# A change to a kernel

A Trainium2 kernel in raw Bass. Each change is traced through the code before it is run; then its result is given, and at the end why.

## The inputs

From the reference program:

~~~python
D_MODEL = 1024
BATCH = 1
SEQ = 256
DEPTH = 1
N_ATTN_HEADS = 8
HEAD_DIM = 64
ATTN_WIDTH = N_ATTN_HEADS * HEAD_DIM
N_RG_BLOCKS = 8
RG_WIDTH = 512
RG_BLOCK = RG_WIDTH // N_RG_BLOCKS
MIX_WIDTH = ATTN_WIDTH + RG_WIDTH
IN_COLS = 3 * ATTN_WIDTH + 2 * RG_WIDTH
DILATED_PATTERNS = ((128, 1), (512, 4), (2048, 16))
BAND_BLOCK = 64
ROPE_THETA = 10000.0
CONV_WIDTH = 4
CONV_PAD_LEFT = 2
CONV_PAD_RIGHT = 1
RG_C = 8.0
N_MEM = 256
N_CROSS_HEADS = 4
CROSS_HEAD_DIM = 128
CROSS_WIDTH = N_CROSS_HEADS * CROSS_HEAD_DIM
D_FF = 4 * D_MODEL
NORM_EPS = 1e-6
NEG_BIG = -1e30
DEPTH_2 = 2
N_BRANCH = 4
BRANCH_WIDTH = 256
MLA_HEADS = 4
MLA_Q_LORA = 384
MLA_KV_LORA = 128
MLA_NOPE = 64
MLA_ROPE = 32
MLA_V = 64
FNET_GROUPS = 4
FNET_GROUP_DIM = 64
DIFF_HEADS = 4
DIFF_HEAD_DIM = 32
HGRN_HEADS = 4
HGRN_KEY_DIM = 64
HGRN_VAL_DIM = 64
HGRN_CHUNK = 64
D_FF_2 = -(-8 * D_MODEL // (3 * 256)) * 256
Q_BLOCK = 128
EPS = 1e-6
IN_TOTAL = sum(IN_WIDTHS)
_drawn_inputs = setup_inputs
def setup_inputs(seed=0):
    out = dict(first_inputs(seed))
    for name, value in second_inputs(seed + 1).items():
        if name != "x":
            out[name + "_2"] = value
    return out
def setup_inputs(seed=0):
    import zlib
    import numpy as np
    out = dict(_drawn_inputs(seed))
    spreads = {}
    factors = {'rg_a_b': 8.0,
     'rg_x_b': 8.0,
     'norm_cross_g': 8.0,
     'norm_mem_g': 4.862,
     'mla_g_qa_2': 8.0,
     'mla_g_kva_2': 8.0,
     'mla_g_qn_2': 8.0,
     'mla_g_kn_2': 8.0,
     'diff_g_qn_2': 8.0,
     'diff_g_kn_2': 8.0,
     'diff_lk2_2': 3.487,
     'diff_g_sub_2': 8.0,
     'hgrn_g_on_2': 7.758,
     'ln_ffn_2': 3.156}
    for name, (base, spread) in spreads.items():
        noise = np.random.default_rng([zlib.crc32(name.encode()), seed]).standard_normal(out[name].shape)
        drawn = base * np.exp(spread * noise) if base else spread * noise
        out[name] = jnp.asarray(drawn.astype(out[name].dtype))
    for name, factor in factors.items():
        out[name] = (out[name] * factor).astype(out[name].dtype)
    return out
~~~

## The kernel

This version passes the check below. Parts that the changes do not touch are left out, as marked.

~~~python
from contextlib import ExitStack
import numpy as np
import concourse.bass as bass
from concourse import mybir
ALU = mybir.AluOpType
ACT = mybir.ActivationFunctionType
F32 = mybir.dt.float32
F32R = mybir.dt.float32r
BF16 = mybir.dt.bfloat16
I32 = mybir.dt.int32
AX_X = mybir.AxisListType.X
P = 128
D = 1024
S = 256
TT = S // P
KT = D // P
L2 = 2
EPS = 1e-6
PIECE = 2048
RING = 3
SPLITS = 2
BANK = 32
SLOT = PIECE + BANK
FEATURE = ("u", "y", "q", "k", "ck", "cq", "a", "f", "e", "up", "gu", "gate")
RG_C = 8.0
LEVELS = (128, 64, 32, 16, 8, 4, 2, 1)
MASKED = (32, 16, 8, 4, 2, 1, 0)
N_PIECES_1 = 54
N_PIECES_2 = 69
NP = N_PIECES_1 + L2 * N_PIECES_2
LAMBDA_INIT = [0.8 - 0.6 * float(np.exp(-0.3 * l)) for l in range(L2)]
RSQRT_MAGIC = 0x5F3759DF
TWO_PI_HI = 6.28125
TWO_PI_MID = 0.0019350051879882812
TWO_PI_LO = 2.0 * np.pi - TWO_PI_HI - TWO_PI_MID
ROUND = 1.5 * 2.0 ** 23
C_IDENT = 0
C_FREQ = C_IDENT + P
C_LOGC = C_FREQ + 1
C_COS = C_LOGC + TT * S
C_SIN = C_COS + TT * 16
C_DFTD = C_SIN + TT * 16 + 1
C_DFTC = C_DFTD + 2 * P
C_DFTS = C_DFTC + TT * S
C_MASK = C_DFTS + TT * S
C_SIZE = C_MASK + len(MASKED) * P
LOADED = ("norm_mix_g", "norm_mem_g")
GAINS = ("norm_mix_g", "norm_cross_g", "norm_mem_g", "norm_mlp_g", "ln_mix_0", "ln_mix_1", "ln_ffn_0", "ln_ffn_1", "norm_final_g")
V_GAIN = 0
V_CONVW = V_GAIN + len(GAINS) * KT
V_CONVB = V_CONVW + 16
V_RGB = V_CONVB + 4
V_LAM = V_RGB + 16
V_QA = V_LAM + 8
V_LB = V_QA + 4 * L2
V_ZG = V_LB + 4 * L2
V_SIZE = V_ZG + 2 * L2
R_FINAL = 0
R_LAYER = D
R_QN, R_DQN, R_SUB, R_ON, R_LQ = 0, 192, 256, 320, 384
R_PER = 512
R_SIZE = R_LAYER + L2 * R_PER
A_HID_HI, A_HID_LO = 0, 8192
A_PROD = 16384
A_RG_R, A_RG_I, A_RG_T, A_RG_A = 0, 2048, 4096, 6144
A_XT = 0
A_Q1 = 8192
A_K1 = A_Q1 + 1024
A_V1 = A_K1 + 1024
A_CQ = A_K1
A_CO = A_Q1
A_U = A_V1 + 1024
UPAD = S + 3
A_UC = A_U + 4 * UPAD + 4
A_YG = A_UC + 1024
A_RGW = A_YG + 1024
A_ROPE = A_RGW + 16 * P
A_CK = A_ROPE
A_CV = A_ROPE + 1024
A_SC1 = A_ROPE + 2048
A_GATE = 0
A_VC = 4096
A_SG = A_VC + 1024
A_HO = A_SG + 512
A_DO = A_HO + 512
A_HQ = A_DO + 512
A_KK = A_HQ + 1024
A_E = A_KK + 1024
A_F = A_E + 4 * (S + 1)
A_ZB = A_F + 1024
A_DT = A_ZB + 1024
A_SC = A_DT + 1024
A_VM = A_SC + 6 * 512
A_ZA = A_VM + 512
A_CT = A_ZA + 1024
A_Z = A_CT + 1024
A_QKT = A_Z + 1536
A_ST = A_ZA
A_X = A_ST + 2048
A_KL = A_ZB
A_QL = A_SC
A_SCR = A_SC + 2048
A_KR = 0
A_LK = A_GATE + 3072
A_FK = A_X + 2048
ARENA = A_QKT + 2048
assert A_FK + 1024 <= ARENA and A_SC1 + 6 * 512 <= ARENA
def attention_plan():
    heads = [("dil", h, 1) for h in range(8)] + [("cross", h, 1) for h in range(4)]
    for l in range(L2):
        heads += [(f"mla{l}", h, 1) for h in range(4)]
        heads += [(f"diff{l}", h, 2) for h in range(4)]
    plan, unit = {}, 0
    for n, (phase, h, k) in enumerate(heads):
        plan[phase, h] = (n, unit, k)
        unit += k
    return heads, plan
HEADS, ATT = attention_plan()
EVEN = {n: sum(1 for m in HEADS[:n + 1] if m[0][:3] in ("dil", "mla") and m[1] % 2 == 0) for n in range(len(HEADS))}
HEAD_OF_UNIT = [(phase, h) for phase, h, k in HEADS for _ in range(k)]
def build(nc, x_d, mem_d, xt_d, memt_d, pos_d, const_d, vec_d, row_d, rgw_d, pieces_d, out_d):
    with ExitStack() as ctx:
        def sb(name, shape, dt=F32):
            return ctx.enter_context(nc.sbuf_tensor(name, shape, dt))
        def sem(name):
            return ctx.enter_context(nc.semaphore(name))
# ... lines 127 to 129 left out
        sb("between_operands", [P, 44])
        ring = sb("ring", [P, RING, PIECE])
        sb("weights", [P, 2 * SPLITS * SLOT + 2 * BANK])
        weights0 = nc.sbuf_base - 4 * (2 * SPLITS * SLOT + 2 * BANK)
        w_hi = nc.alloc_sbuf_tensor_at("w_hi", [P, SPLITS * SLOT + BANK], F32R, offset=weights0)
        w_lo = nc.alloc_sbuf_tensor_at("w_lo", [P, SPLITS * SLOT + BANK], F32R, offset=weights0 + 4 * SPLITS * SLOT)
        h = sb("h", [P, TT, D])
        xs = sb("xs", [P, TT, D])
        oT = sb("oT", [P, KT, S])
        W = sb("W", [P, ARENA])
# ... lines 140 to 145 left out
        vec = sb("vec", [P, V_SIZE])
        row = sb("row", [P, R_SIZE])
        junk = sb("junk", [P, D], BF16)
        stat = sb("stat", [P, 512])
        rrow = sb("rrow", [P, S])
        psum = [ctx.enter_context(nc.psum_tensor(f"bank{b}", [P, 512], F32)) for b in range(8)]
        def at(off, *dims):
            n = int(np.prod(dims))
            v = W[:, off:off + n]
            if len(dims) == 1:
                return v
            names = "abcd"[:len(dims)]
            return v.rearrange(f"p ({' '.join(names)}) -> p {' '.join(names)}", **dict(zip(names[1:], dims[1:])))
# ... lines 159 to 170 left out
        def col(name, n):
            if name not in cols:
                at0 = sum(k for _, k in cols.values())
                assert at0 + n <= 512, at0
                cols[name] = (at0, n)
            at0, n = cols[name]
            return stat[:, at0:at0 + n]
# ... lines 178 to 196 left out
        s_weight_high, s_weight_low = sem("weights_high"), sem("weights_low")
# ... lines 198 to 212 left out
        s_max, s_exp, s_prob = sem("max_ready"), sem("exp_ready"), sem("prob_ready")
        s_conv, s_rec = sem("conv_ready"), sem("rec_ready")
        s_rg_exponent, s_rg_tanh_exp, s_rg_square, s_rg_root = sem("rg_exponent"), sem("rg_tanh_exp"), sem("rg_square"), sem("rg_root")
        s_softplus_in = sem("softplus_in")
        s_softplus_exp = sem("softplus_exp")
        s_angles, s_trig, s_rope = sem("angles_ready"), sem("cos_sin_ready"), sem("rope_done")
        s_even, s_read = sem("even_value_done"), sem("piece_read")
        s_token_side = sem("token_side_ready")
        s_bound_in, s_bound_exp, s_bounds, s_f, s_log_f, s_hgrn_k = (sem(n) for n in ("lb_in", "lb_exp", "lb_ready", "f_ready", "log_f_ready", "hgrn_k_ready"))
        s_keys, s_log_k, s_cleared = sem("keys_of_forget"), sem("log_key_ready"), sem("level_keys_cleared")
        s_decay_log, s_decay, s_query, s_key = (sem(n) for n in ("decay_log", "decay", "level_queries", "level_keys"))
        s_lambda_in, s_lambda_exp = sem("lambda_in"), sem("lambda_exp")
        s_merged = sem("merged_ready")
        s_pads_zeroed = sem("pads_zeroed")
        s_h_normed, s_out = sem("h_normed"), sem("out_stored")
        def wait_filled(eng, name):
            b, use = jobs[name]
            eng.wait_ge(filled[b], use + 1)
            return psum[b]
        def wait_drained(eng, name):
            b, use = jobs[name]
            eng.wait_ge(drained[b], use + 1)
        def drains(ins, name):
            ins.then_inc(drained[jobs[name][0]], 1)
        def raw(p):
            return ring[:, p % RING, :]
        def loads_of(p):
            return 16 * (p // RING + (p % RING != 0))
        def wait_read(eng, p):
            if isinstance(last_job[p], int):
                eng.wait_ge(s_read, last_job[p])
            else:
                wait_filled(eng, last_job[p])
        steps = []
        split = []
        split_of = {}
        def piece(n=PIECE, form=None):
            nonlocal pieces
            if n:
                split_of[pieces] = len(split)
                split.append((pieces, n, form if pieces else None))
            pieces += 1
            return pieces - 1
        pieces = 0
        def proj(name, l=None, js=range(2), n=PIECE):
            return [("proj", name, l, j, piece(n, "feat" if name in FEATURE else "tok")) for j in js]
        def half_of(w, q, half):
            _, n, form = split[q]
            c0 = half * (n // 2 + BANK) if form == "feat" else half * n // 2 + BANK * (q % SPLITS) * (n == PIECE)
            c0 += SLOT * (q % SPLITS)
            return w[:, c0:c0 + n // 2]
        def whole(w, q):
            _, n, form = split[q]
            c0 = SLOT * (q % SPLITS)
            if form == "feat":
                return w[:, c0:c0 + n + 2 * BANK].rearrange("p (a c) -> p a c", a=2)[:, :, 0:n // 2]
            c0 += BANK * (q % SPLITS) * (n == PIECE)
            return w[:, c0:c0 + n].rearrange("p (a c) -> p a c", a=2)
        def token_weights(w, q, k):
            c0 = (SLOT + BANK) * (q % SPLITS)
            return w[:, c0:c0 + PIECE].rearrange("p (k c) -> p k c", k=k)
        def wait_low(eng, q):
            eng.wait_ge(s_weight_low, q + 1)
        def attend(heads, filler=(), first=0, long=False):
            filler, count = list(filler), len(heads)
            for i in range(count + 3):
                turn = [("turn", *heads[i - 2])] if 2 <= i <= count + 1 else []
                if i < count:
                    steps.append(("score", *heads[i]))
                if long:
                    steps.extend(turn)
                if 1 <= i <= count:
                    steps.append(("prob", *heads[i - 1]))
                late = []
                if filler and i >= first:
                    now = filler.pop(0)
                    if None in now:
                        now, late = now[:now.index(None)], now[now.index(None) + 1:]
                    steps.extend(now)
                if not long:
                    steps.extend(turn)
                if 3 <= i:
                    steps.append(("value", *heads[i - 3]))
                steps.extend(late)
            for more in filler:
                steps.extend(more)
        steps.append(("setup",))
        steps.append(("norm", "norm_mix_g"))
        u, y, q, k, v = (proj(name) for name in ("u", "y", "q", "k", "v"))
        steps += [u[0], ("high", y[0][-1]), ("low", y[0][-1]), ("memscale", "norm_mix_g"), u[1], ("high", y[1][-1]), ("uscale",), ("low", y[1][-1]), ("conv", 0)]
        steps += [y[0], ("high", q[0][-1]), ("low", q[0][-1]), ("conv", 1), y[1], ("high", q[1][-1]), ("low", q[1][-1]), ("angles",), ("gelu",)]
        steps += [("trig",), ("high", k[0][-1]), ("rggate", 0), q[0], q[1], ("high", k[1][-1]), ("rggate", 1)]
        (ck0, ck1), (cv0,), wouts, (cq0, cq1), (cv1,) = proj("ck"), proj("cv", js=(0,)), proj("wout", js=range(4)), proj("cq"), proj("cv", js=(1,))
        co = proj("co")
        pe, act, dve = (lambda step, engine=engine: (engine, step) for engine in ("PE", "ACT", "DVE"))
        dil, cross = (lambda kind, hd, phase=phase: (kind, phase, hd) for phase in ("dil", "cross"))
        steps += [dve(("norm", "norm_mem_g")), pe(k[0]), ("low", k[1][-1]), ("rgA", 0, v[0][-1]), ("rgI",), pe(k[1]), dve(k[0]),
                  ("low", v[0][-1]), ("rgB", 0), act(("norm", "norm_mem_g")), pe(v[0]), ("high", v[1][-1]), dve(k[1]), ("rgA", 1, None), ("low", v[1][-1]),
                  pe(dil("score", 0)), ("memlow", 0), ("high", ck0[-1]), pe(dil("score", 2)), dve(dil("score", 0)), ("rgB", 1), act(dil("score", 0)),
                  pe(v[1]), ("low", ck0[-1]), act(v[0]), ("rgS",), ("memlow", 1), dve(dil("score", 1)), pe(ck0), ("high", ck1[-1]), ("rgC", 0),
                  act(dil("score", 1)), ("low", ck1[-1]), act(v[1]), ("memsq",), dve(dil("score", 2)), pe(ck1), dve(dil("prob", 0)),
                  dve(dil("score", 3)), ("high", cv0[-1]), dve(dil("prob", 1)), ("rgC", 1), act(dil("prob", 0)), act(dil("prob", 1)),
                  act(dil("score", 2)), pe(dil("turn", 0)), ("low", cv0[-1]), pe(dil("score", 4)), act(dil("score", 3)), act(dil("turn", 0)),
                  dve(dil("prob", 2)), pe(dil("turn", 1)), dve(dil("prob", 3)), act(dil("prob", 2)), dve(dil("score", 4)), pe(dil("score", 6)),
                  act(dil("turn", 1)), dve(dil("score", 5)), act(dil("score", 4)), pe(dil("value", 0)), act(dil("prob", 3)), dve(dil("prob", 4)),
# ... lines 318 to 338 left out
        steps.append(("norm", "norm_mlp_g"))
        ups = proj("up", js=range(16))
        steps += [*ups[:4], ("params",), *ups[4:]]
        steps += proj("down", js=range(16))
        assert pieces == N_PIECES_1
        for l in range(L2):
            steps.append(("norm", f"ln_mix_{l}"))
            a, (f0,), (kr,), (f1,) = proj("a", l), proj("f", l, (0,)), proj("kr", l, (0,), KT * 32 + 96), proj("f", l, (1,))
            b, c, e, (hg,) = proj("b", l), proj("c", l), proj("e", l), proj("hg", l, (0,))
            gates = [("gate", l, g, half, piece(form="feat")) for g in range(4) for half in range(2)]
            steps += [a[0], ("high", f0[-1]), ("low", f0[-1]), ("layerstat", l), a[1], f0, ("finalscale", l)]
            steps += [kr, ("high", b[0][-1]), ("lora", l), ("low", b[0][-1]), dve(f1), ("znorm", l, 0), pe(f1), act(f1), ("high", b[1][-1]), ("low", b[1][-1]), ("forget", l, 0), ("znorm", l, 1)]
# ... lines 351 to 357 left out
            steps += pairs("decay", 0)
            steps.append(("merge", l, 0, piece(0)))
            steps += pairs("query", 0) + pairs("decay", 1)
            steps.append(("merge", l, 1, piece(0)))
            steps += pairs("query", 1)
            steps.append(("diffout", l))
            gates = [("gate", l, g, half, piece(form="feat")) for g in range(4, 7) for half in range(2)]
            third = ("merge", l, 2, piece(0))
            gates += [("gate", l, 7, half, piece(form="feat")) for half in range(2)]
            for i in range(len(LEVELS) + 1):
                if i < 7:
# ... lines 369 to 382 left out
                elif i == 6:
                    steps.append(third)
            fourth = ("merge", l, 3, piece(0))
            wouts = proj("wout", l, range(4))
            steps += [("low", gates[7][-1]), ("hval", l), gates[6], ("low", wouts[0][-1]), gates[7], act(("hout", l)), fourth, *wouts]
            steps.append(("norm", f"ln_ffn_{l}"))
            steps += proj("gu", l, range(22))
            steps += proj("wd", l, range(11))
        assert pieces == NP, pieces
        norms = list(LOADED) + [s[1] for s in steps if s[0] == "norm" and s[1] not in LOADED]
        kr_piece = [s[-1] for s in steps if s[:2] == ("proj", "kr")]
        plain_steps = [s[1] if s[0] in ("PE", "ACT", "DVE") else s for s in steps]
        piece_after = {s[1]: next(t[-1] for t in plain_steps[i:] if t[0] == "proj") for i, s in enumerate(plain_steps) if s[0] == "norm"}
        stats = ["norm_mix_g", "norm_mem_g"] + [n for s in steps if s[0] == "norm" and s[1] not in LOADED
                                                for n in (["final"] if s[1] == "ln_mix_0" else []) + [s[1]]]
        rs_of = {n: i + 1 - (i > stats.index("final")) for i, n in enumerate(stats)}
        side_order = [(l, what) for l in range(L2) for what in ("z", "b", "do", "ho")]
        def norm_input(name):
            def drained_by(job):
                b, use = jobs[job]
                return drained[b], use + 1
# ... lines 404 to 411 left out
            if name in ("final", "ln_mix_1"):
                tag = "down" if name == "final" else "wd0"
                return [(c, tt, 512 * c, 512, *drained_by(f"{tag}.{tt}{c}")) for tt in range(TT) for c in range(2)]
            tag = {"norm_cross_g": "wout", "ln_ffn_0": "wout0", "ln_ffn_1": "wout1"}[name]
            return [(j, tt, 256 * j, 256, *drained_by(f"{tag}.{j}" + "b" * (tag != "wout" and j == 0 and tt == 1))) for j in range(4) for tt in range(TT)]
        def job_of(name, l, j):
            return f"{name}{'' if l is None else l}.{j}"
        def product_of(name, l, j):
            return j if name == "up" else 16 + 11 * l + j // 2
        block = ctx.enter_context(nc.Block())
        @block.tensor
        def _(pe):
            rot = {"g": 0, "m": 0}
            banks = {"g": (0, 1, 2), "m": (3, 4, 5, 6, 7)}
            def fill(name, group):
                if isinstance(group, int):
                    b = group
                else:
                    b = banks[group][rot[group] % len(banks[group])]
                    rot[group] += 1
                if uses[b]:
                    pe.wait_ge(drained[b], uses[b])
                jobs[name] = (b, uses[b])
                uses[b] += 1
                return psum[b]
            def full(ins, name):
                ins.then_inc(filled[jobs[name][0]], 1)
            reads = 0
            def loaded(p):
                pe.wait_ge(piece_loaded[p % RING], loads_of(p))
                return raw(p)
            def mm(out, lhsT, rhs, first, last):
                return nc.tensor.matmul(out, lhsT, rhs, start=first, stop=last)
            def first_gemm(job, p):
                opened = (fill(job, "g"), fill(job + "b", "m"))
                hi, lo = (w[:, 0:PIECE].rearrange("p (k c) -> p k c", k=KT) for w in (w_hi, w_lo))
                for kh in range(2):
                    pe.wait_ge(s_weight_high, kh + 1)
# ... lines 450 to 465 left out
                last_job[p] = job + "b"
            def gemm(job, group, p, form, n=256, parts=None, ks=None, x_hi=x_hi, x_lo=x_lo, between=None, apart=False):
                q = split_of[p]
                bank = fill(job, group)
# ... lines 470 to 473 left out
                def product(half, k, w, x, first, last):
                    lhsT, rhs = (w[k][:, half * P:(half + 1) * P], x[:, k, :]) if form == "feat" else (x[:, k, half * P:(half + 1) * P], w[k])
                    return mm((bank, second)[half][:, half * 256:half * 256 + n], lhsT, rhs, first, last)
                if apart:
# ... lines 478 to 527 left out
            def rstd_row(before):
                pe.wait_ge(s_rs, rs_of[before])
                rs = col("rs." + before, TT)
                bank = fill(f"{before}.rstd", "m")
                for tt in range(TT):
                    ins = mm(bank[:, tt * P:(tt + 1) * P], rs[:, tt:tt + 1].broadcast_to([P, P]), ident, True, True)
                full(ins, f"{before}.rstd")
            def plain(name, group, src, w, kts, n, p=None):
                for tt in range(TT):
                    bank = fill(f"{name}.{tt}", group)
                    for i, k in enumerate(kts):
                        ins = mm(bank[:, 0:n], src[:, k, tt * P:(tt + 1) * P], w[:, i, :], i == 0, i == len(kts) - 1)
                    full(ins, f"{name}.{tt}")
                if p is not None:
                    last_job[p] = f"{name}.{TT - 1}"
            def turns(name, src, tiles, group="m"):
                for j in range(0, tiles, 2):
                    job = f"{name}.{j // 2}"
                    bank = fill(job, group)
                    for jj in range(min(2, tiles - j)):
                        for tt in range(TT):
                            piece = src(j + jj, tt)
                            ins = nc.tensor.transpose(bank[0:piece.shape[1], jj * S + tt * P:jj * S + (tt + 1) * P], piece, ident)
                    full(ins, job)
            def score_operands(phase, hd, j):
# ... lines 553 to 566 left out
            def scores(group):
                opened = [(fill(f"score{a}", "m"), score_operands(phase, head, j), f"score{a}") for a, phase, head, j in group]
                for qt in range(TT):
                    for f in range(len(opened[0][1])):
                        for bank, ops, name in opened:
                            lhs, rhs = ops[f]
                            ins = mm(bank[:, qt * S:(qt + 1) * S], lhs(qt), rhs, f == 0, f == len(ops) - 1)
                            if qt == TT - 1 and f == len(ops) - 1:
                                full(ins, name)
            for step in steps:
# ... lines 577 to 587 left out
                elif kind == "norm" and step[1] not in LOADED:
                    name = step[1]
                    for j in range(KT // 2):
                        for _, tt, c0, n, s_in, value in norm_input("final" if name == "ln_mix_0" else name):
                            if c0 < 256 * (j + 1) and c0 + n > 256 * j:
                                pe.wait_ge(s_in, value)
                        turns(f"{name}.{j}", lambda k, tt: h[:, tt, (2 * j + k) * P:(2 * j + k + 1) * P], 2)
                elif kind == "proj":
                    _, name, l, j, p = step
                    job = job_of(name, l, j)
# ... lines 598 to 602 left out
                        def parts(k):
                            if k % 2:
                                return None
                            i = k // 2
                            if before in LOADED:
                                return ((s_norm_high, s_norm_high_dve)[i % 2], 2 + i // 2 + 1), (s_norm_low, 4 * LOADED.index(before) + i + 1)
                            high = s_norm_all, 4 * (norms.index(before) - len(LOADED)) + i + 1
                            b, use = jobs[f"{before}.{i}.0"]
                            return high, (drained[b], use + 1)
                    elif name == "wout" and j == 0 and l is None:
                        ks = (0, 1, 4, 5, 6, 7, 2, 3)
                        def parts(k):
                            if k > 4:
                                return None
                            if k == 4:
                                return (s_mix_high, mixes.index("rec") + 1), (s_mix_low, 1)
                            b, use = jobs[f"value.dil{k}"]
                            return (s_mix_high, mixes.index(k) + 1), (drained[b], use + 1)
                    elif name == "wout" and j == 0:
                        def parts(k):
                            if k % 2:
                                return None
                            return (s_merged_high, 4 * l + k // 2 + 1), (s_merged_low, 4 * l + k // 2 + 1)
                    if (name, j) == ("y", 0):
                        def between():
                            rstd_row("norm_mix_g")
                    elif (name, j) == ("cq", 1):
                        def between():
                            for n in ("cq.0", "ck.0", "ck.1"):
                                wait_drained(pe, n)
                            scores([(ATT["cross", n][1], "cross", n, 0) for n in range(2)])
                    if (name, j) == ("u", 0):
                        first_gemm(job, p)
                    elif name in ("q", "k", "u", "y", "cq", "a", "e", "f"):
                        gemm(job, "g", p, "feat", parts=parts, between=between)
                    elif name == "ck":
                        gemm(job, "g", p, "feat", parts=parts, x_hi=mem_hi, x_lo=mem_lo)
                    elif name == "cv":
                        gemm(job, "g", p, "tok", x_hi=mem_hi, x_lo=mem_lo)
                    elif name in ("v", "wout", "b", "c", "hg"):
                        gemm(job, "g", p, "tok", parts=parts, ks=ks, apart=(name, j) == ("wout", 0) and l is not None)
                    elif name in ("up", "gu"):
                        gemm(job, "m", p, "feat", parts=parts, between=between)
                    elif name == "co":
                        q = split_of[p]
# ... lines 648 to 663 left out
                    elif name == "kr":
# ... lines 665 to 668 left out
                        for i, (w, x) in enumerate(((w_hi, x_hi), (w_hi, x_lo), (w_lo, x_hi))):
                            for k in range(KT):
                                ins = mm(bank[:, 0:S], w[:, SLOT * (q % SPLITS) + 32 * k:SLOT * (q % SPLITS) + 32 * k + P], x[:, k, :], i == k == 0, i == 2 and k == KT - 1)
                        full(ins, job)
                        sq = at(A_ZA, 4, S)
# ... lines 674 to 679 left out
                        full(ins, f"ss{l}")
                    elif name in ("down", "wd"):
                        tag = job_of(name, l, "")
                        count = 16 if name == "down" else 11
                        q = split_of[p]
                        hi, lo = (token_weights(w, q, 2) for w in (w_hi, w_lo))
                        if j == 0:
                            oldest = banks["m"][rot["m"] % len(banks["m"])]
                            rot["m"] += 1
                            acc = {(tt, c): fill(f"{tag}{tt}{c}", (oldest, 0, 1, 2)[2 * tt + c]) for tt in range(TT) for c in range(2)}
                        pe.wait_ge(s_hidden_low, (j if name == "down" else product_of("gu", l, 2 * j)) + 1)
                        pe.wait_ge(s_weight_high, 2 * (q + 1))
                        passes = ((hi, hid_hi), (hi, hid_lo), (lo, hid_hi))
                        def accumulate(tt, c, i):
                            w, x = passes[i]
                            for k in range(2):
                                ins = mm(acc[tt, c][:, :], x[:, 2 * j + k, tt * P:(tt + 1) * P], w[:, k, 512 * c:512 * c + 512],
                                         i == j == k == 0, i == 2 and k == 1 and j == count - 1)
                            return ins
# ... lines 699 to 854 left out
                elif kind == "gate":
                    _, l, g, half, p = step
                    def hout():
                        pe.wait_ge(s_token_side, side_order.index((l, "ho")) + 1)
                        ho = at(A_HO, TT, 256)
                        turns(f"hout{l}", lambda k, tt: ho[:, tt, k * P:(k + 1) * P], 2)
                    gemm(f"gate{l}.{g}{half}", "g", p, "feat", between=hout if (g, half) == (7, 1) else None)
                elif kind == "merge":
                    _, l, br, p = step
# ... lines 864 to 873 left out
                    for j in range(4):
                        job = f"merge{l}.{br}{j}"
                        bank = fill(job, "g")
                        for jj in range(2):
                            for k in range(2):
                                c0 = (2 * j + jj) * P
                                ins = mm(bank[:, jj * S:(jj + 1) * S], w[:, k, c0:c0 + P], oT[:, 2 * br + k, :], k == 0, k == 1)
                        full(ins, job)
                    last_job[p] = job
# ... lines 883 to 917 left out
        def _(sp):
            def load_piece(p):
                if p >= RING:
                    old = p - RING
                    if old in split_of:
                        wait_low(sp, split_of[old])
                    if old not in split_of or split[split_of[old]][1] < PIECE:
                        wait_read(sp, old)
                sp.dma_start(raw(p), pieces_d[p]).then_inc(piece_loaded[p % RING], 16)
            for half in range(2):
                for j in (2 * half, 2 * half + 1):
                    sp.dma_start(x_t[:, 2 * j:2 * j + 2, :], xt_d[:, 512 * j:512 * j + 512].rearrange("p (k t) -> p k t", k=2)).then_inc(s_xt[j], 16)
                cut = slice(half * PIECE // 2, (half + 1) * PIECE // 2)
                sp.dma_start(ring[:, 0, cut], pieces_d[0][:, cut]).then_inc(s_first_loaded[half], 16)
            load_piece(1)
# ... lines 933 to 937 left out
            for p in range(RING, NP):
# ... lines 939 to 947 left out
                elif p == RING + 16:
                    sp.dma_start(row[:], row_d).then_inc(s_row, 16)
            for c in range(2):
                for tt in range(TT):
# ... lines 952 to 956 left out
        def _(pool):
            n_link = 0
            def link(ins):
                nonlocal n_link
                n_link += 1
                ins.then_inc(pool_link, 1)
                pool.wait_ge(pool_link, n_link)
# ... lines 964 to 983 left out
            def rope_tables(l):
                cos, sin = (const[:, c:c + TT * 16].rearrange("p (a d) -> p a d", a=TT)[:, :, None, :].broadcast_to([P, TT, 2, 16])
                            for c in (C_COS, C_SIN))
                for which, (r0, n) in enumerate(((R_QN, 96), (R_DQN, 32))):
                    r0 += R_LAYER + l * R_PER
                    g = row[:, r0:r0 + 2 * n].rearrange("p (a d) -> p a d", a=2)[:, None, :, n - 32:n].broadcast_to([P, TT, 2, 32])
                    tc, ts = (rope_t[:, which, i, :].rearrange("p (a b d) -> p a b d", a=TT, b=2) for i in range(2))
                    nc.gpsimd.tensor_tensor(tc[:, :, :, 0:16], g[:, :, :, 0:16], cos, ALU.mult)
# ... lines 992 to 1019 left out
        def _(act):
            n_link = 0
            def link(ins):
                nonlocal n_link
                n_link += 1
                ins.then_inc(act_link, 1)
                act.wait_ge(act_link, n_link)
            def copy(out, in_, scale=1.0):
                return nc.scalar.activation(out, in_, ACT.Copy, scale=scale)
            def bank2(bank):
                return bank[:].rearrange("p (a t) -> p a t", a=2)
            done = 0
            def split_ahead(p, ahead=1):
                nonlocal done
                while done < min(split_of[p] + 1 + ahead, len(split)):
                    q, (pp, n, _) = done, split[done]
                    done += 1
                    if pp:
                        act.wait_ge(piece_loaded[pp % RING], loads_of(pp))
                    if q >= SPLITS:
                        wait_read(act, split[q - SPLITS][0])
                    for half in range(2):
                        cut = slice(half * n // 2, (half + 1) * n // 2)
                        copy(half_of(w_hi, q, half), raw(pp)[:, cut]).then_inc(s_weight_high, 1)
# ... lines 1044 to 1048 left out
            def squares(name, parts):
                inputs = norm_input(name)
                src = mem_tok if name == "norm_mem_g" else xs if name == "ln_mix_0" else h
                ss = col("ss." + name, 4 * TT)
                for i, (part, tt, c0, n, s_in, value) in enumerate(inputs):
                    if part in parts:
                        act.wait_ge(s_in, value)
                        ins = nc.scalar.activation(junk[:, 0:n], src[:, tt, c0:c0 + n], ACT.Square, accum_out=ss[:, TT * part + tt:TT * part + tt + 1])
                        if i < len(inputs) - 1:
                            link(ins)
                        else:
                            ins.then_inc(s_sumsq, 1)
            def gate_tanh():
                while scaled_gates:
                    l, g, half = scaled_gates.pop()
                    k = (4 * g + 2 * half) % 16
                    gate = at(A_GATE, 16, S)[:, k:k + 2, :]
                    wait_drained(act, f"gate{l}.{g}{half}")
                    nc.scalar.activation(gate, gate, ACT.Tanh, scale=0.5).then_inc(s_gate, 1)
            for step in steps:
# ... lines 1069 to 1073 left out
                kind = step[0]
                p = step[-1] if kind in ("proj", "gate") else None
                if kind == "high":
                    split_ahead(step[1], 0)
# ... lines 1078 to 1081 left out
                if kind in ("norm", "memscale", "memsq", "layerstat"):
                    name = {"memsq": "norm_mem_g", "layerstat": "ln_mix_0"}.get(kind) or step[1]
                    if kind == "norm":
# ... lines 1085 to 1093 left out
                        for j in (0, 2):
                            if name == "norm_mix_g":
# ... lines 1096 to 1098 left out
                                half = j // 2
                                cut = slice(half * PIECE // 2, (half + 1) * PIECE // 2)
                                ins.then_inc(s_norm_high, 1)
                                act.wait_ge(s_first_loaded[half], 16)
# ... lines 1103 to 1149 left out
                elif kind == "prob" and step[1] == "dil":
# ... lines 1151 to 1154 left out
                    copy(p0[:, 1, :], p0[:, 1, :], rs[:, 1:2]).then_inc(s_prob, 1)
                elif kind == "proj":
                    _, name, l, j, _ = step
                    job = job_of(name, l, j)
# ... lines 1159 to 1164 left out
                    def high_part(m):
                        wait_drained(act, f"up.{m}" if m < 16 else f"gu{(m - 16) // 11}.{(m - 16) % 11 * 2 + 1}")
                        k = 2 * (m if m < 16 else (m - 16) % 11)
                        copy(hid_hi[:, k:k + 2, :], product[:, m % 2, :].rearrange("p (a t) -> p a t", a=2)).then_inc(s_hidden_high, 1)
# ... lines 1169 to 1207 left out
                    elif name == "up" or name == "gu" and (j == 1 or j and j % 2 == 0):
# ... lines 1209 to 1216 left out
                        else:
                            wait_drained(act, job)
                            nc.scalar.activation(product[:, m % 2, :], product[:, m % 2, :], ACT.Silu).then_inc(s_silu, 1)
                    elif name in ("down", "wd") and j == 0:
                        high_part(15 if name == "down" else product_of("gu", l, 21))
                elif kind == "lora":
                    l = step[1]
# ... lines 1224 to 1421 left out
        def _(dve):
            n_link = 0
            v = nc.vector
            def link(ins):
                nonlocal n_link
                n_link += 1
                ins.then_inc(dve_link, 1)
                dve.wait_ge(dve_link, n_link)
            def bank2(bank):
                return bank[:].rearrange("p (a t) -> p a t", a=2)
            def rsqrt(x, y, t, n, s_done=None):
                link(v.tensor_scalar(t.bitcast(I32), x.bitcast(I32), 1, None, ALU.logical_shift_right))
                link(v.tensor_scalar(y.bitcast(I32), t.bitcast(I32), -1.0, float(RSQRT_MAGIC), ALU.mult, ALU.add))
                for i in range(3):
                    link(v.tensor_tensor(t, y, y, ALU.mult))
                    link(v.scalar_tensor_tensor(t, t, -0.5, x, ALU.mult, ALU.mult))
                    ins = v.scalar_tensor_tensor(y, t, 1.5, y, ALU.add, ALU.mult)
                    if i < 2 or s_done is None:
                        link(ins)
                    else:
                        ins.then_inc(s_done, 1)
            def heads_norm(zv, groups, n, scratch, s_sq=None, value=0):
                sq = scratch[:, 0:groups * n].rearrange("p (a g n) -> p a g n", a=TT, n=n)
                ss, rs, t = col("hn.ss", 32)[:, 0:groups], col("hn.rs", 32)[:, 0:groups], col("hn.t", 32)[:, 0:groups]
                if s_sq is None:
                    link(v.tensor_tensor(sq, zv, zv, ALU.mult))
                else:
                    dve.wait_ge(s_sq, value)
                link(v.tensor_reduce(ss, sq.rearrange("p a g n -> p (a g) n"), AX_X, ALU.add))
                link(v.tensor_scalar(ss, ss, 1.0 / n, EPS, ALU.mult, ALU.add))
                rsqrt(ss, rs, t, groups)
                return rs
            def rope32(x, which, heads, product, part):
                tc, ts = (rope_t[:, which, i, :].rearrange("p (a d) -> p a d", a=2 * TT)[:, :, None, :].broadcast_to([P, 2 * TT, heads, 32]) for i in range(2))
                n = 2 * TT * heads * 32
                t0, t1 = (t[:, 0:n].rearrange("p (a g d) -> p a g d", a=2 * TT, d=32) for t in (product, scratch_xs))
                if part == 0:
                    return v.tensor_tensor(t0, x, tc, ALU.mult)
                v.tensor_tensor(t1[:, :, :, 0:16], x[:, :, :, 16:32], ts[:, :, :, 0:16], ALU.mult)
                link(v.tensor_tensor(t1[:, :, :, 16:32], x[:, :, :, 0:16], ts[:, :, :, 16:32], ALU.mult))
                return v.tensor_tensor(x, t0, t1, ALU.add)
            def level_decay(l, i, hp):
                idx, half = (l * len(LEVELS) + i) * 2 + hp, LEVELS[i]
                nb = S // (2 * half)
                E, F = at(A_E, 4, S + 1), at(A_F, 4, S)
                if idx >= 4:
                    dve.wait_ge(s_key, idx - 3)
                    dve.wait_ge(s_query, idx - 3)
                x = at(A_X + 512 * (idx % 4), 2 * S).rearrange("p (g b w c) -> p g b w c", g=2, w=2, c=half)
                fk, f5 = (f[:, 2 * hp:2 * hp + 2, :].rearrange("p g (b w c) -> p g b w c", w=2, c=half) for f in (at(A_FK, 4, S), F))
                mid = E[:, 2 * hp:2 * hp + 2, half:S:2 * half][:, :, :, None].broadcast_to([P, 2, nb, half])
                v.tensor_tensor(x[:, :, :, 0, :], mid, fk[:, :, :, 0, :], ALU.subtract)
                v.tensor_tensor(x[:, :, :, 1, :], f5[:, :, :, 1, :], mid, ALU.subtract).then_inc(s_decay_log, 1)
            def level_query(l, i, hp):
                idx = (l * len(LEVELS) + i) * 2 + hp
                dve.wait_ge(s_decay, idx + 1)
                if i == 0:
                    wait_drained(dve, f"value.diff{l}3")
                    dve.wait_ge(s_hq, l + 1)
                if idx >= 4:
                    prev = idx - 4
                    wait_filled(dve, f"level{prev // (2 * len(LEVELS))}.{prev // 2 % len(LEVELS)}{prev % 2}")
                q = at(A_HQ, 4 * S)[:, hp * 512:(hp + 1) * 512]
                v.tensor_tensor(at(A_QL + 512 * (idx % 4), 2 * S), q, at(A_X + 512 * (idx % 4), 2 * S), ALU.mult).then_inc(s_query, 1)
            def level_place(l, i, hp):
                job = f"level{l}.{i}{hp}"
                bank = wait_filled(dve, job)[:].rearrange("p (g s c) -> p g s c", g=2, s=2)
                sT = at(A_ST + 1024 * hp, 2, 4, P)
                wait_drained(dve, f"level{l}.{i - 1}{hp}")
                m0 = C_MASK + (i - 2) * P
                mask = const[:, m0:m0 + P].bitcast(I32)[:, None, None, :].broadcast_to([P, 2, 2, P])
                drains(v.copy_predicated(sT[:, :, 0:4:3, :], mask, bank), job)
            def split_ahead(p, ahead=1):
                nonlocal done
                while done < min(split_of[p] + 1 + ahead, len(split)):
                    q, (pp, n, _) = done, split[done]
                    if q == 1:
                        low_half(0)
                        low_half(1)
                        continue
                    done += 1
                    dve.wait_ge(s_weight_high, 2 * (q + 1))
                    rows = raw(pp)[:, 0:n].rearrange("p (a c) -> p a c", a=2)
                    v.tensor_tensor(whole(w_lo, q), rows, whole(w_hi, q).bitcast(F32), ALU.subtract).then_inc(s_weight_low, 1)
            def low_half(half):
                nonlocal done
                q, (pp, n, _) = done, split[done]
                dve.wait_ge(s_weight_high, 2 * q + 1 + half)
                ins = v.tensor_tensor(half_of(w_lo, q, half), raw(pp)[:, half * n // 2:(half + 1) * n // 2], half_of(w_hi, q, half).bitcast(F32), ALU.subtract)
                if half == 1:
                    ins.then_inc(s_weight_low, 1)
                    done += 1
            def product_low(m):
                k = 2 * (m if m < 16 else (m - 16) % 11)
                dve.wait_ge(s_hidden_high, m + 1)
                v.tensor_tensor(hid_lo[:, k:k + 2, :], product[:, m % 2, :].rearrange("p (a t) -> p a t", a=2),
                                hid_hi[:, k:k + 2, :].bitcast(F32), ALU.subtract).then_inc(s_hidden_low, 1)
            def merged_low(l, j):
                dve.wait_ge(s_merged_high, 4 * l + j + 1)
                v.tensor_tensor(x_lo[:, 2 * j:2 * j + 2, :], merged[:, 2 * j:2 * j + 2, :], x_hi[:, 2 * j:2 * j + 2, :].bitcast(F32),
                                ALU.subtract).then_inc(s_merged_low, 1)
            done = 0
            v.memset(at(A_SC1, S), 0.0).then_inc(s_warm, 1)
            for step in steps:
# ... lines 1526 to 1530 left out
                kind = step[0]
                p = step[-1] if kind in ("proj", "gate") else None
                ends_gates = kind == "gate" and step[2:4] in ((3, 1), (7, 1))
                ends_block = kind == "proj" and (step[1], step[3]) in (("down", 15), ("wd", 10))
                if kind == "low":
                    split_ahead(step[1], 0)
# ... lines 1537 to 1563 left out
                elif kind in ("norm", "memscale", "memrs"):
                    name = "norm_mem_g" if kind == "memrs" else step[1]
                    if (kind, name) == ("norm", "norm_mix_g"):
# ... lines 1567 to 1577 left out
                        for half in range(2):
# ... lines 1579 to 1583 left out
                            for j in (2 * half, 2 * half + 1):
# ... lines 1585 to 1589 left out
                                ins.then_inc(s_norm_low, 1)
                            cut = slice(half * PIECE // 2, (half + 1) * PIECE // 2)
                            dve.wait_ge(s_weight_high, half + 1)
                            v.tensor_tensor(w_lo[:, cut], raw(0)[:, cut], w_hi[:, cut].bitcast(F32), ALU.subtract).then_inc(
# ... lines 1594 to 1619 left out
                    if name == "ln_mix_0":
                        dve.wait_ge(s_row, 16)
                        wait_filled(dve, "cv.1")
                        for tt in range(TT):
                            v.tensor_tensor(xs[:, tt, :], h[:, tt, :], row[:, R_FINAL:R_FINAL + D], ALU.mult).then_inc(s_hg, 1)
                        continue
                    for stat_name in [name] * (kind != "norm" or name not in LOADED):
# ... lines 1627 to 1675 left out
                elif kind == "proj":
# ... lines 1677 to 1689 left out
                    def scale(out):
                        drains(v.tensor_tensor(out, bank2(wait_filled(dve, job)), scaled, ALU.mult), job)
                    if name in ("q", "k"):
# ... lines 1693 to 1697 left out
                        C = cs[:, None, 0, :].broadcast_to([P, 2, S])
# ... lines 1699 to 1736 left out
                    elif name == "co":
                        for tt in range(TT):
                            hh = h[:, tt, 512 * j:512 * j + 512]
                            drains(v.tensor_tensor(hh, wait_filled(dve, f"{job}.{tt}")[:], hh, ALU.add), f"{job}.{tt}")
                    elif (name, j) in (("down", 15), ("wd", 10)):
                        for c in range(2):
                            for tt in range(TT):
                                job = job_of(name, l, f"{tt}{c}")
                                hh = h[:, tt, 512 * c:512 * c + 512]
                                rs = col("rs2" if name == "down" else f"rs.ln_ffn_{l}", TT)
                                drains(v.scalar_tensor_tensor(hh, wait_filled(dve, job)[:], rs[:, tt:tt + 1], hh, ALU.mult, ALU.add), job)
                            if done < len(split):
                                low_half(c)
                    elif (name, j) in (("down", 0), ("wd", 0)):
                        product_low(15 if name == "down" else product_of("gu", l, 21))
                    elif name == "up":
                        m = product_of(name, l, j)
# ... lines 1754 to 1779 left out
                elif kind == "params":
# ... lines 1781 to 1792 left out
                    for ll in range(L2):
                        r0 = R_LAYER + ll * R_PER + R_LQ
                        lq = row[:, r0:r0 + 128].rearrange("p (a d) -> p a d", a=4)
                        prod = scratch_xs[:, 0:64].rearrange("p (a d) -> p a d", a=2)
                        link(v.tensor_tensor(prod, lq[:, 0:2, :], lq[:, 2:4, :], ALU.mult))
# ... lines 1798 to 1800 left out
                elif kind == "forget" and step[2] == 1:
                    l = step[1]
                    F = at(A_F, 4 * S)
# ... lines 1804 to 1823 left out
                elif kind == "scan":
                    _, l, hd = step
                    E, F = at(A_E, 4, S + 1), at(A_F, 4, S)
# ... lines 1827 to 1833 left out
                elif kind == "shift":
                    l = step[1]
                    E, F, FK, LK = at(A_E, 4, S + 1), at(A_F, 4, S), at(A_FK, 4, S), at(A_LK, 4, S)
# ... lines 1837 to 1965 left out
                elif kind in ("diffnorm", "hval"):
# ... lines 1967 to 1980 left out
                    r0 = R_LAYER + l * R_PER + g0
                    g = row[:, r0:r0 + 64][:, None, None, :].broadcast_to([P, TT, 4, 64])
                    ins = v.tensor_tensor(o, o, g, ALU.mult)
                    if kind == "hval":
# ... lines 1985 to 2057 left out
    for n, half in enumerate(MASKED):
# ... lines 2059 to 2061 left out
def fold(w):
    k = w.shape[0] // P
    return w.reshape(k, P, -1).transpose(1, 0, 2).reshape(P, -1)
def pack_pieces(a):
    pieces = []
    def put(*parts):
        parts = [fold(p) for p in parts]
        n = sum(p.shape[1] for p in parts)
        pieces.append(np.concatenate(parts + ([np.zeros((P, PIECE - n), np.float32)] if n < PIECE else []), axis=1))
    def columns(w, n=256):
        for c in range(0, w.shape[1], n):
            put(w[:, c:c + n])
    def rows(w, n=256):
        for r in range(0, w.shape[0], n):
            put(w[r:r + n])
# ... lines 2077 to 2133 left out
def pack_rows(a):
    r = [a["norm_final_g"]]
    for l in range(L2):
        r += [a[n + "_2"][l] for n in ("mla_g_qn", "mla_g_kn", "diff_g_qn", "diff_g_kn", "diff_g_sub", "hgrn_g_on",
                                       "diff_lq1", "diff_lq2", "diff_lk1", "diff_lk2")]
    r = np.concatenate(r)
    assert r.shape == (R_SIZE,)
    return np.ascontiguousarray(np.broadcast_to(r, (P, R_SIZE)))
def pack_rg(a):
    out = np.zeros((P, 2, 4, 2, P), np.float32)
    for ax, n in enumerate(("rg_a_w", "rg_x_w")):
        w = a[n][0]
        for z in range(2):
            for g in range(8):
                p0 = 64 * (g % 2)
                out[p0:p0 + 64, z, g // 2, ax, p0:p0 + 64] = w[z, g]
    return out.reshape(P, 16 * P)
def kernel(**inputs):
# ... lines 2152 to 2167 left out
    args = [nc.dram_tensor(n, v.shape, mybir.dt.from_np(v.dtype), kind="ExternalInput").ap() for n, v in arrays.items()]
    args.append(nc.dram_tensor("out", (S, D), F32, kind="ExternalOutput").ap())
# ... lines 2170 to 2173 left out
~~~

## The check

Each version is built for the chip and then run in the instruction-level simulator with its race detector on. The run must end, and the outputs must be finite and agree with the reference within bounds. A version can fail by a data race, a semaphore race, a deadlock, NaN or inf, wrong values, a read of memory that it has not written, or a refusal by the build. The simulator fills memory that was never written with NaN and refuses most reads of bytes that still belong to an earlier tile. The race detector takes semaphore waits and drains, with what follows from them, as order. Queue order serves between TensorE's matmuls and transposes, except in the row-tile case below; on another engine it does not order a compute instruction's write after an earlier compute instruction's read, whatever the distance. It also counts as data races, when nothing orders them, two engines on one PSUM bank and 32-partition quadrant, reads included; two matmuls from different row tiles of one tiling mode into one bank and quadrant; and two Pool instructions in which different Q7 cores both read or both write the same 16 partitions, the cores being counted from each operand's start partition. A wait on an engine's compute instruction covers its earlier compute instructions. Most reads of SBUF or PSUM bytes last written under another tensor's name are refused, padding included.

## Change 1, to the kernel above

~~~diff
--- before.py
+++ after.py
@@ -21,6 +21,7 @@
 SPLITS = 2
 BANK = 32
 SLOT = PIECE + BANK
+ASIDE = 8
 FEATURE = ("u", "y", "q", "k", "ck", "cq", "a", "f", "e", "up", "gu", "gate")
 RG_C = 8.0
 LEVELS = (128, 64, 32, 16, 8, 4, 2, 1)
@@ -255,10 +256,13 @@
             return pieces - 1
         pieces = 0
         def proj(name, l=None, js=range(2), n=PIECE):
-            return [("proj", name, l, j, piece(n, "feat" if name in FEATURE else "tok")) for j in js]
+            return [("proj", name, l, j, piece(n, "feat" if name in FEATURE else "row" if name in ("down", "wd") else "tok")) for j in js]
+        def token_start(q):
+            _, n, form = split[q]
+            return (BANK * (q % SPLITS) + ASIDE * (form == "tok")) * (n == PIECE)
         def half_of(w, q, half):
             _, n, form = split[q]
-            c0 = half * (n // 2 + BANK) if form == "feat" else half * n // 2 + BANK * (q % SPLITS) * (n == PIECE)
+            c0 = half * (n // 2 + BANK) if form == "feat" else half * n // 2 + token_start(q)
             c0 += SLOT * (q % SPLITS)
             return w[:, c0:c0 + n // 2]
         def whole(w, q):
@@ -266,10 +270,10 @@
             c0 = SLOT * (q % SPLITS)
             if form == "feat":
                 return w[:, c0:c0 + n + 2 * BANK].rearrange("p (a c) -> p a c", a=2)[:, :, 0:n // 2]
-            c0 += BANK * (q % SPLITS) * (n == PIECE)
+            c0 += token_start(q)
             return w[:, c0:c0 + n].rearrange("p (a c) -> p a c", a=2)
         def token_weights(w, q, k):
-            c0 = (SLOT + BANK) * (q % SPLITS)
+            c0 = SLOT * (q % SPLITS) + token_start(q)
             return w[:, c0:c0 + PIECE].rearrange("p (k c) -> p k c", k=k)
         def wait_low(eng, q):
             eng.wait_ge(s_weight_low, q + 1)
~~~

### Trace

1. The diff by hunk.
 - Hunk 1 adds `ASIDE = 8`, in fp32 columns.
 - Hunk 2 gives "down" and "wd" the form "row". It adds `token_start(q)`, which is zero for a short piece, otherwise `BANK * (q % SPLITS)`, plus 8 for "tok". `half_of` uses it for `w_hi` and `w_lo`.
 - Hunk 3 makes `whole` and `token_weights` use it too.
 - No semaphore, PSUM bank or shape is altered.

2. Do writers and readers still agree on a start? For "tok", `half_of`, `whole` and `token_weights` all give `SLOT*(q%2) + 32*(q%2) + 8`: 8 for even q, 2120 for odd q. For "row" they give 0 and 2112, the old values. `down` and `wd` read through `token_weights(w, q, 2)`, so they keep the old placement. Piece 0 has form None and start 0, matching `w_lo[:, cut]` and the `w_hi` view `w[:, 0:PIECE]` in `first_gemm`. The piece kr has n = 8*32+96 = 352, so its start is `SLOT*(q%2)`, matching its `mm` line. This closes. The operand reads inside `gemm` are partly left out.

3. Do slices stay inside the tensors? Each is declared `SPLITS * SLOT + BANK` = 4192 wide. An even tok piece of full size covers [8, 2056), below 2080. An odd one covers [2120, 4168), below 4192. There is no out of bounds access.

4. Do the two tensors stay apart in bytes? `w_hi` starts at weights0 and `w_lo` at `weights0 + 4 * SPLITS * SLOT`, column 4160. The declared width 4192 of `w_hi` thus runs 32 columns into `w_lo`: `w_hi` column 4160+i is `w_lo` column i. Before the change an odd tok piece was [2112, 4160) and an odd feat piece ended at 3136+1024 = 4160, so nothing was stored in the shared columns through `w_hi`. Now `w_hi` [4160, 4168) of an odd tok piece is `w_lo` [0, 8).

5. Who uses `w_lo` [0, 8)? An even tok piece of full size starts at 8 and stays clear. An even feat piece stores its first half at [0, 1024), and an even row piece starts at 0. The question is whether an odd tok piece stands next to an even feat one.

6. Creation order counts: u 0,1; y 2,3; q 4,5; k 6,7; v 8,9; ck 10,11; cv0 12; wout 13-16; cq 17,18; cv1 19; co 20,21; up 22-37; down 38-53, totalling 54 as asserted. There q = p. Piece 9 (v1) is odd tok, and piece 10 (ck0) is even feat.

7. Trip at q = 9. ACT writes `w_hi` [2120, 3144) and [3144, 4168). `w_lo` of q = 8 is at [8, 2056), so this write does not damage it. PE later reads `w_hi` up to 4168 for `pe(v[1])`.

8. Trip at q = 10. `("low", ck0[-1])` makes DVE run `dve.wait_ge(s_weight_high, 2 * (q + 1))`, value 22, then write `whole(w_lo, 10)`, which covers [0, 1024) and so the tail of piece 9 in `w_hi`. What orders that after v1's matmuls? The ACT side of 22 ran `wait_read(act, split[q - SPLITS][0])`, the read of piece 8, v0. It says nothing of v1. The load of piece 10 reuses the ring place of piece 7, and `wait_low` there is for 7.

9. Could another DVE wait cover v1? PE does v0, score 0, score 2, v1. DVE's printed steps around it are `dve(dil("score", 0))` and ("rgB", 1) before the low step; score 0 is filled before v1 on PE. v1's results are taken by `act(v[1])`, which comes after `("low", ck0[-1])` in the list. The rg bodies are left out, but they have no reason in the printed steps to involve v1. PE's reads of [4160, 4168) and DVE's write are therefore unordered. Engines run independently unless a semaphore stands between them, as the Trainium skill's architecture page states.

10. Does it recur? Piece 19 (cv1, odd tok) beside 18 (cq1, even feat): ACT's high part of 19 waits only for the read of 17, and writes `w_hi` [4160, 4168) over `w_lo` [0, 8) of 18, which cq1's low pass still needs. Its pass can read bytes last stored under `w_hi`, or wrong values. Pieces 21 and 22 (co, up) repeat the case of 9 and 10. The two-deep reuse rule protects q-2, never q-1.

11. Forecast: the first collision met is the DVE store of ck0's low part into `w_lo` [0, 8) against PE's v1 reads of `w_hi` [4160, 4168). It lacks an order on any schedule, so a data race is expected first. A refusal over the other tensor's bytes is the rival form; wrong values come behind both.

Verdict before the run: it fails with a data race (chance of passing: 4 in 100).

### Result

The version failed with a data race.

~~~text
RaceCondition: Single-core race (core 0)
WRITE(w_lo_50) without proper synchronization with prior op READ(w_hi_49) which is PE instruction #514, but this WRITE is only synchronized with PE instructions through #465.
Prior Instruction I-634 :  PE Matmult out=[dt.float32@bank0_set+256:[[512, 128], [1, 256]]] in=[dt.float32r@w_hi_49_set+3912:[[4192, 128], [1, 256]], dt.float32r@x_lo_set+1920:[[2048, 128], [1, 128]]] start_tensor_calc=False stop_tensor_calc=False tile_size=(128, 128) tile_position=(0, 0) 
Current Instruction I-12767 : DVE TensorTensor wait:S[weights_high]>=22 out=[dt.float32r@w_lo_50_set:[[4192, 128], [1056, 2], [1, 1024]]] in=[dt.float32@ring_set+2048:[[6144, 128], [1, 2048]], dt.float32@w_hi_49_set:[[4192, 128], [1056, 2], [1, 1024]]] op=AluOpType.subtract  update:S[weights_low]++1
~~~

## Trying a fix

Steps 4, 8 and 9 found this: the write of w_lo_50, behind weights_high >= 22, meets PE #514's read of w_hi_49, with PE ordered only through #465. The repair here separates the bytes for every piece; starting w_lo BANK columns later uses the 32 spare reserved columns.

~~~diff
--- before.py
+++ after.py
@@ -134,5 +134,5 @@
         weights0 = nc.sbuf_base - 4 * (2 * SPLITS * SLOT + 2 * BANK)
         w_hi = nc.alloc_sbuf_tensor_at("w_hi", [P, SPLITS * SLOT + BANK], F32R, offset=weights0)
-        w_lo = nc.alloc_sbuf_tensor_at("w_lo", [P, SPLITS * SLOT + BANK], F32R, offset=weights0 + 4 * SPLITS * SLOT)
+        w_lo = nc.alloc_sbuf_tensor_at("w_lo", [P, SPLITS * SLOT + BANK], F32R, offset=weights0 + 4 * (SPLITS * SLOT + BANK))
         h = sb("h", [P, TT, D])
         xs = sb("xs", [P, TT, D])
~~~

The area `weights` holds 8384 columns. Now `w_hi` takes [0, 4192) and `w_lo` takes [4192, 8384), so they share no byte and no allocation grows. This covers pieces 9/10, 18/19 and 21/22 alike. All reads go by tensor name and keep their starts. The remaining risk is left-out code that uses the last 32 columns or spells out the old start of a tok piece; both are unlikely. Chance of passing: 90 in 100.

The patched version passed the check.

The run confirms that no race, refusal or wrong value remains in the simulator; the patched version was not run on a chip. It does not test the pairs 18/19 and 21/22 apart. The patch cures the fault and keeps every start the change set; it gives up the old 32 shared columns, moving all of `w_lo` by 128 bytes per partition. By the printed layout, moving it by `ASIDE` instead of `BANK` would also clear the stored bytes, though the declared widths would still overlap; that was not run.

## Why change 1 failed

The cause is the code's layout together with the check's demand for an order, from waits or drains and what follows from them, between two engines' accesses to one SBUF byte when at least one is a write. Before the change no order was needed here: odd token and row pieces of full size ended exactly where `w_lo` began, so the declared overlap held no weights stored through `w_hi`, only those of `w_lo`. A chip would be exposed too: the Trainium skill's architecture page calls unsynchronised access to the same memory a real hazard, and here low parts could replace v's high weights.

The trace in hindsight. Step 4 decided it, with steps 8 and 9 for the missing order; the message confirms the shared bytes, the wait and the v1 against ck0 pair. Step 9 rested partly on a guess, since the rg bodies are left out; the message settles that doubt. The further meetings in step 10 follow from the same arithmetic, but their step order is partly left out and they were not run apart. The patched version has none of these overlaps, as the two tensors no longer share a column. Step 11's rival, a refusal over another tensor's bytes, did not come first.

To carry over. When a piece moves inside hand-placed tensors whose declared widths overlap, compare its last column with the neighbour's base address as well as with its own declared width. Where stored bytes meet, either separate them or make the waits cover the adjacent piece as well as the one two back.
